# A change to a kernel

A Trainium2 kernel in Tile. Each change is traced through the code before it is run; then its result is given, and at the end why.

## The inputs

From the reference program:

~~~python
D_MODEL = 1024
BATCH = 1
SEQ = 512
DEPTH = 1
HEAD_DIM = 128
HEADS_PER_GROUP = 4
DILATED_GROUPS = ((128, 1), (512, 4), (2048, 16))
N_GROUPS = 3
N_ATTN_HEADS = N_GROUPS * HEADS_PER_GROUP
ATTN_QKV_WIDTH = N_ATTN_HEADS * HEAD_DIM
ATTN_OUT_WIDTH = HEADS_PER_GROUP * HEAD_DIM
BAND_BLOCK = 128
LRU_WIDTH = D_MODEL
LRU_HEADS = 4
LRU_HEAD_DIM = LRU_WIDTH // LRU_HEADS
CONV_WIDTH = 4
LRU_C = 8.0
D_FF = 2816
REL_BUCKETS = 32
REL_MAX_DISTANCE = 2048
NORM_EPS = 1e-6
N_BRANCHES = 2
W_IN_COLS = 3 * ATTN_QKV_WIDTH + 2 * LRU_WIDTH + N_BRANCHES * D_MODEL
kernel_name = "hybrid_dilated_attn_rglru_macaron"
_drawn_inputs = setup_inputs
def setup_inputs(seed: int = 0) -> dict:
    key = jax.random.key(seed)
    ks = jax.random.split(key, 32)
    f32 = jnp.float32
    def w(k, shape, fan_in):
        return jax.random.normal(k, shape, f32) * (fan_in ** -0.5)
    def gain(k):
        return 1.0 + 0.05 * jax.random.normal(k, (DEPTH, D_MODEL), f32)
    a0 = jax.random.uniform(ks[20], (DEPTH, LRU_WIDTH), f32, 0.9, 0.999)
    s = a0 ** (1.0 / LRU_C)
    a_param = jnp.log(s) - jnp.log1p(-s)
    return {
        "x": jax.random.normal(ks[0], (BATCH, SEQ, D_MODEL), f32),
        "ffn1_norm_pre": gain(ks[1]),
        "ffn1_norm_post": gain(ks[2]),
        "ffn1_w_gate": w(ks[3], (DEPTH, D_MODEL, D_FF), D_MODEL),
        "ffn1_w_up": w(ks[4], (DEPTH, D_MODEL, D_FF), D_MODEL),
        "ffn1_w_down": w(ks[5], (DEPTH, D_FF, D_MODEL), D_FF),
        "mix_norm_pre": gain(ks[6]),
        "mix_norm_post": gain(ks[7]),
        "w_in": w(ks[8], (DEPTH, D_MODEL, W_IN_COLS), D_MODEL),
        "rel_bias_table": 0.2 * jax.random.normal(ks[9], (REL_BUCKETS, N_ATTN_HEADS), f32),
        "conv_w": w(ks[10], (DEPTH, CONV_WIDTH, LRU_WIDTH), CONV_WIDTH),
        "conv_b": 0.02 * jax.random.normal(ks[11], (DEPTH, LRU_WIDTH), f32),
        "lru_w_x": w(ks[12], (DEPTH, LRU_HEADS, LRU_HEAD_DIM, LRU_HEAD_DIM), LRU_HEAD_DIM),
        "lru_b_x": 0.02 * jax.random.normal(ks[13], (DEPTH, LRU_HEADS, LRU_HEAD_DIM), f32),
        "lru_w_a": w(ks[14], (DEPTH, LRU_HEADS, LRU_HEAD_DIM, LRU_HEAD_DIM), LRU_HEAD_DIM),
        "lru_b_a": 0.02 * jax.random.normal(ks[15], (DEPTH, LRU_HEADS, LRU_HEAD_DIM), f32),
        "lru_a_param": a_param,
        "w_attn_branch": w(ks[16], (DEPTH, ATTN_OUT_WIDTH, D_MODEL), ATTN_OUT_WIDTH),
        "w_rec_branch": w(ks[17], (DEPTH, LRU_WIDTH, D_MODEL), LRU_WIDTH),
        "w_out": w(ks[18], (DEPTH, D_MODEL, D_MODEL), D_MODEL),
        "ffn2_norm_pre": gain(ks[21]),
        "ffn2_norm_post": gain(ks[22]),
        "ffn2_w_gate": w(ks[23], (DEPTH, D_MODEL, D_FF), D_MODEL),
        "ffn2_w_up": w(ks[24], (DEPTH, D_MODEL, D_FF), D_MODEL),
        "ffn2_w_down": w(ks[25], (DEPTH, D_FF, D_MODEL), D_FF),
    }
def setup_inputs(seed=0):
    import zlib
    import numpy as np
    out = dict(_drawn_inputs(seed))
    spreads = {}
    factors = {'lru_b_x': 8.0, 'lru_b_a': 8.0, 'ffn2_norm_post': 3.566}
    for name, (base, spread) in spreads.items():
        noise = np.random.default_rng([zlib.crc32(name.encode()), seed]).standard_normal(out[name].shape)
        drawn = base * np.exp(spread * noise) if base else spread * noise
        out[name] = __import__('jax').numpy.asarray(drawn.astype(out[name].dtype))
    for name, factor in factors.items():
        out[name] = (out[name] * factor).astype(out[name].dtype)
    return out
~~~

## The kernel

This version passes the check below. Parts that the changes do not touch are left out, as marked.

~~~python
import math
from contextlib import ExitStack
import numpy as np
import concourse.bass as bass
import concourse.tile as tile
from concourse import mybir
from concourse._compat import with_exitstack
F32 = mybir.dt.float32
F32R = mybir.dt.float32r
AF = mybir.ActivationFunctionType
ALU = mybir.AluOpType
AX = mybir.AxisListType
P = 128
T = 512
# ... lines 15 to 21 stand in the diff
HB = 256
RAW_W = 2048
NEG = -1.0e30
AHEAD = 100
EVAC = 200
# ... lines 27 to 41 stand in the diff
            plan.append((("in", 12 + g * 4 + h), 1024))
        plan.append((("in", 24 + h), 1024))
        if h % 2 == 0:
            for g in (1, 2):
                for k4 in range(2):
                    plan.append((("v", g, h // 2, k4), 1024))
    ffn(1)
    del plan[:4]
    for k in range(KC):
        plan.insert(k, (("start", k), 512))
    for h in range(NH):
        qkv(h)
    for c in range(KC):
        plan.append((("in", 52 + c), 1024))
    for m in range(KC):
        plan.append((("attn", m), 512))
    for h in range(NH):
        for c in (2 * h, 2 * h + 1):
            plan.append((("in", 36 + c), 1024))
        for c in (2 * h, 2 * h + 1):
            plan.append((("in", 44 + c), 1024))
        plan.append((("lru", h), 1024))
        for c in GATE1[h]:
            plan.append((("in", 60 + c), 1024))
    for m in range(KC):
        plan.append((("rec", m), 1024))
    for m in range(KC):
        plan.append((("out", m), 1024))
    ffn(2)
    return plan
def stream_groups():
    groups, cur, w = [], [], 0
    for key, width in stream_plan():
        if w + width > RAW_W or (cur and cur[0][0][0] == "start"):
            groups.append(cur)
            cur, w = [], 0
        cur.append((key, w, width))
        w += width
    groups.append(cur)
# ... lines 81 to 83 left out
for _n, _w in (("g1a", 8), ("g1b", 8), ("gma", 8), ("gmb", 8), ("g2a", 8), ("g2b", 8),
               ("cw", 32), ("cb", 8), ("bx", 8), ("ba", 8), ("ap", 8)):
    SMALL[_n] = (_o, _w)
    _o += _w
SMALL_W = _o
CONST_W = 2 * 128 + 4
@with_exitstack
def hybrid_layer(ctx: ExitStack, tc: tile.TileContext, xT: bass.AP, wst: bass.AP, small: bass.AP,
                 consts: bass.AP, bias: bass.AP, out: bass.AP):
# ... lines 93 to 110 stand in the diff
    ident = cst[:, 0:P]
    same = cst[:, P:2 * P]
    msk = cst[:, 2 * P:2 * P + 4]
    DVE.memset(ones, 1.0)
# ... lines 115 to 124 stand in the diff
            w = grp[-1][1] + grp[-1][2]
            raw = wpool.tile([P, RAW_W], F32, name="raw", tag="raw", bufs=2)
            src = bass.AP(tensor=wst.tensor, offset=wst.offset + state["off"], ap=[[w, P], [1, w]])
            nc.sync.dma_start(raw[:, :w], src)
            state["raw"] = raw
            state["off"] += w * P
        k, o, w = grp[i]
        assert k == key, (k, key)
        src = state["raw"][:, o:o + w]
        if i + 1 == len(grp):
# ... lines 135 to 160 stand in the diff
        return wt[:, :n * P].rearrange("p (k c) -> p k c", c=P)
    def split(dh, dl, src):
        ACT.activation(dh, src, AF.Copy)
        DVE.tensor_sub(dl, src, dh.bitcast(F32))
    def acc_ps():
        return psum.tile([P, T], F32, name="acc", tag="acc", bufs=5)
    def aux_ps():
        return psum.tile([P, T], F32, name="aux", tag="aux", bufs=3)
    def tmp(name):
        return tpool.tile([P, T], F32, name=name, tag="t")
    def mm3(ps, wh, wl, xh, xl, first, last):
        PE.matmul(ps, wh, xh, start=first, stop=False)
# ... lines 173 to 193 stand in the diff
    def halves(sl):
        return (sl,) if sl.stop - sl.start == HB else HALVES
    def ntile(name, bufs):
        return npool.tile([P, HB], F32, name=name, tag=name, bufs=bufs)
    def sq_add(acc, src, sl, first, apart=False):
        for s in halves(sl):
            if first:
                ACT.activation(acc[:, s], src(s), AF.Square)
            else:
                q = ntile("sq", 2)
                ACT.activation(q, src(s), AF.Square)
                if apart:
                    return q
                DVE.tensor_add(acc[:, s], acc[:, s], q)
    def rstd(acc, r, sl, extra=None):
        for s in halves(sl):
            ps = aux_ps()[:, :HB]
            PE.matmul(ps, ones, acc[:, s], start=True, stop=extra is None)
            if extra is not None:
                PE.matmul(ps, ones, extra, start=False, stop=True)
            v, y = ntile("v", 2), ntile("y", 2)
            ACT.activation(y, ps, AF.Abs_reciprocal_sqrt, bias=eps, scale=1.0 / D)
            DVE.tensor_scalar(v, ps, 1.0 / D, EPS, op0=ALU.mult, op1=ALU.add)
            DVE.tensor_mul(v, v, y)
            DVE.scalar_tensor_tensor(v, v, -0.5, y, op0=ALU.mult, op1=ALU.mult)
            DVE.scalar_tensor_tensor(r[:, s], v, 1.5, y, op0=ALU.add, op1=ALU.mult)
    def warm(acc):
# ... lines 221 to 241 stand in the diff
        tails = {}
        for m in range(KC - nl):
            ps = acc_ps()
            gemm(ps, fetch(key(m)), x)
            evac(m, ps, FULL)
            sq_add(acc, lambda s: facc[:, m, s], FULL, m == 0)
# ... lines 248 to 254 stand in the diff
                gemm(ps, wts[m - KC + nl], x, sl)
                evac(m, ps, sl)
                last = sq_add(acc, lambda s: facc[:, m, s], sl, m == 0, end and m == KC - 1)
                ACT.activation(facc[:, m, sl], facc[:, m, sl], AF.Copy, scale=gain(gi, m))
                tails[sl.start] = last
                if m == KC - nl and sl.start:
                    rstd(acc, rp, HALVES[0], tails[0])
        for sl in HALVES:
            if sl.start:
                rstd(acc, rp, sl, tails[HB])
            for m in range(KC):
                if m % 2 == 0:
                    residual(rp, m, sl)
                nxt(sl, m)
# ... lines 269 to 314 stand in the diff
    for _ in range(WARM):
        PE.matmul(wu[:, :P], ones, ones, start=True, stop=True)
    wts = fetch_start()
    first = [acc_ps() for _ in range(4)]
    for k in range(KC):
        wh, wl, raw = wts[k]
        pre_norm(u1, "g1a", k, FULL)
# ... lines 322 to 328 stand in the diff
        o, w = SMALL[nm]
        DVE.tensor_scalar(ghalf[:, i * 8:i * 8 + 8], sm[:, o:o + w], 0.5, None, op0=ALU.mult)
    nc.sync.dma_start(cst, consts)
    um = [None]
    r2 = npool.tile([P, T], F32, name="r", tag="r", bufs=2)
# ... lines 334 to 347 stand in the diff
            return ap.rearrange("q (b p r) -> q p b r", b=4, p=4)
        def pbr(ap):
            return ap.rearrange("q (p b r) -> q p b r", p=4, b=4)
        def evac(t, ps, g):
            if g == 0:
                DVE.tensor_mul(nat(t), pbr(ps), pbr(r2))
            else:
                DVE.tensor_mul(t, ps, r2)
        rcol = apool.tile([P, 4], F32, name="rcol")
        vpair = {}
        def values_pair(i):
            for g in (1, 2):
                pss = [acc_ps().rearrange("q (b c) -> q b c", b=2) for _ in range(2)]
                for k4 in range(2):
                    wh, wl = (t.rearrange("p (k c) -> p k c", k=4) for t in fetch(("v", g, i, k4)))
                    for kk in range(4):
                        k = 4 * k4 + kk
                        for b in range(4):
# ... lines 366 to 372 stand in the diff
                    ACT.activation(vpair[g][:, b, :], pss[b // 2][:, b % 2, :], AF.Copy, scale=rcol[:, b:b + 1])
        def qkv(hd, first=None):
            q, k, v, keys = [], [], [], []
            for g in range(NG):
                keys += [("in", g * 4 + hd), ("in", 12 + g * 4 + hd)]
            pss = gemm_first(keys[:4], um) if first else []
            if first:
                pt = aux_ps()
                for b in range(4):
                    PE.transpose(pt[:, b * P:(b + 1) * P], r2[:, b * P:(b + 1) * P], ident)
                ACT.activation(rcol, pt.rearrange("q (b c) -> q b c", b=4)[:, :, 0], AF.Copy)
            for i in range(6):
                if i < len(pss):
# ... lines 386 to 392 stand in the diff
                (q, k)[i % 2].append(t)
            ps = acc_ps()
            gemm(ps, fetch(("in", 24 + hd)), um)
            vn = apool.tile([P, T], F32, name="vn", tag="vn", bufs=1)
            evac(vn, ps, 0)
            pt = aux_ps()
            for b in range(4):
                PE.transpose(pt[:, b * P:(b + 1) * P], vn[:, b * P:(b + 1) * P], ident)
            v0 = apool.tile([P, 4, P], F32, name="v0", tag="v0", bufs=2)
            ACT.activation(v0, pt.rearrange("q (b c) -> q b c", b=4), AF.Copy)
            if hd % 2 == 0:
                values_pair(hd // 2)
            cs = slice(hd % 2 * P, hd % 2 * P + P)
# ... lines 406 to 408 left out
        scale = 1.0 / math.sqrt(P)
        def attend(hd, heads):
            q, k, vt = heads
            bs = apool.tile([P, 512], F32, name="bs", tag="bs", bufs=1)
            nc.sync.dma_start(bs, bias[hd])
            st = apool.tile([P, 2, NG, 4], F32, name="st", tag="st", bufs=2)
            stn = apool.tile([P, 2, 4], F32, name="stn", tag="stn", bufs=2)
            p0 = [facc[:, 0, :], facc[:, 1, :]]
            sp = [aux_ps(), aux_ps()]
            PE.matmul(sp[0][:, 0:128], q[0][:, 0:P], k[0][:, 0:P], start=True, stop=True)
# ... lines 419 to 478 left out
            w0 = apool.tile([P, 4, 1], F32, name="w0", tag="w0", bufs=2)
            exchange(w0, e[:, 0:1, :], 1)
            def transposed(i, blocks):
                ps, o = aux_ps(), 0
                for b in blocks:
                    PE.transpose(ps[:, o:o + P], b, ident)
                    o += P
                t = facc[:, i, :]
                ACT.activation(t[:, :o], ps[:, :o], AF.Copy)
                return t
            pts = []
            for g in (1, 2):
                pv = pg[g - 1]
                DVE.tensor_mul(pv, pv, e[:, g, :, None].to_broadcast([P, 4, P]))
                pts.append(transposed(3 + g, [pv[:, b, :] for b in range(4)]))
            for b in range(4):
                DVE.tensor_scalar(win[b], win[b], w0[:, b, :], None, op0=ALU.mult)
            ta = transposed(6, [p0[0][:, i * P:(i + 1) * P] for i in range(3)])
            tb = transposed(7, [p0[1][:, i * P:(i + 1) * P] for i in range(4)])
            om = aux_ps()
            for g in (1, 2):
                for b in range(4):
                    PE.matmul(om[:, b * P:(b + 1) * P], vt[g][:, b, :], pts[g - 1][:, b * P:(b + 1) * P],
                              start=g == 1 and b == 0, stop=False, skip_group_check=True)
            on = pbr(om)
            for i, (b, j) in enumerate(((0, 0), (1, 0), (1, 1), (2, 1), (2, 2), (3, 2), (3, 3))):
# ... lines 505 to 512 stand in the diff
                qkvs[hd + 1] = qkv(hd + 1)
        apool_cm.__exit__(None, None, None)
        for c in range(KC):
            ps = acc_ps()
            gemm(ps, fetch(("in", 52 + c)), um)
            DVE.tensor_mul(facc[:, c, :], ps, r2)
            ACT.activation(facc[:, c, :], facc[:, c, :], AF.Sigmoid)
        for c in range(KC):
            ps = acc_ps()
            gemm(ps, fetch(("attn", c)), attn)
# ... lines 523 to 529 stand in the diff
        def s8(name):
            return lpool.tile([P, 8], F32, name=name)
        o, w = SMALL["ap"]
        av = sm[:, o:o + w]
        na, ab, ex, zz, z2, po = (s8(n) for n in ("na", "ab", "ex", "zz", "z2", "po"))
        sp4, sp8 = s8("sp4"), s8("sp8")
        DVE.tensor_scalar(na, av, -1.0, None, op0=ALU.mult)
        DVE.tensor_tensor(ab, av, na, op=ALU.min)
        ACT.activation(ex, ab, AF.Exp)
        DVE.tensor_scalar(zz, ex, 2.0, None, op0=ALU.add)
# ... lines 540 to 547 left out
        DVE.tensor_scalar(na, na, 0.0, None, op0=ALU.max)
        DVE.scalar_tensor_tensor(po, po, 2.0, na, op0=ALU.mult, op1=ALU.add)
        DVE.tensor_scalar(sp4, po, 4.0, None, op0=ALU.mult)
        DVE.tensor_scalar(sp8, po, -8.0, None, op0=ALU.mult)
# ... lines 552 to 554 left out
            return ap.rearrange("q (p i) -> q p i", p=4)
        for hd in range(NH):
            xcs, xch, xcl, gel = [], [], [], []
            for j in range(2):
                c = 2 * hd + j
                ps = acc_ps()
                gemm(ps, fetch(("in", 36 + c)), um)
                xr = lpool.tile([P, 3 + T], F32, name="xr", tag="xr", bufs=2)
# ... lines 563 to 569 stand in the diff
                        DVE.scalar_tensor_tensor(xc, xr[:, t:t + T], col("cw", t * 8 + c), xc,
                                                 op0=ALU.mult, op1=ALU.add)
                    split(xh, xl, xc)
                xcs.append(xc)
                xch.append(xh)
                xcl.append(xl)
            for j in range(2):
                c = 2 * hd + j
                ps = acc_ps()
                gemm(ps, fetch(("in", 44 + c)), um)
                ge = lpool.tile([P, T], F32, name="ge", tag="ge", bufs=2)
                with tc.high_priority(offset=EVAC):
                    DVE.tensor_mul(ge, ps, r2)
                ACT.activation(ge, ge, AF.Gelu_apprx_tanh)
                gel.append(ge)
            wh, wl = fetch(("lru", hd))
            a_ = wh.rearrange("p (w i c) -> p w i c", w=2, i=2)
            b_ = wl.rearrange("p (w i c) -> p w i c", w=2, i=2)
            gates = []
            for j in range(2):
                c = 2 * hd + j
                gs = []
                for w, bn in ((1, "ba"), (0, "bx")):
                    ps = aux_ps()
                    for i in range(2):
                        js = slice(j * P, (j + 1) * P)
                        mm3(ps, a_[:, w, i, js], b_[:, w, i, js], xch[i], xcl[i], i == 0, i == 1)
                    g = lpool.tile([P, T], F32, name="gt", tag="gt", bufs=4)
                    ACT.activation(g, ps, AF.Sigmoid, bias=col(bn, c))
                    gs.append(g)
                gates.append(gs)
            for j in range(2):
                c = 2 * hd + j
                ga, gx = gates[j]
                th, r0 = tmp("th"), tmp("r0")
                ACT.activation(th, ga, AF.Tanh, scale=sp4[:, c:c + 1])
                ACT.activation(r0, ga, AF.Exp, scale=sp8[:, c:c + 1])
                ACT.activation(r0, r0, AF.Copy, bias=0.5, scale=0.5)
                DVE.scalar_tensor_tensor(ga, th, 1.0, r0, op0=ALU.add, op1=ALU.mult)
                DVE.scalar_tensor_tensor(r0, ga, 2.0, r0, op0=ALU.subtract, op1=ALU.mult)
                DVE.tensor_mul(ga, th, r0)
                ACT.activation(ga, ga, AF.Copy, bias=1.0, scale=2.0)
                ACT.activation(th, th, AF.Sqrt)
                DVE.scalar_tensor_tensor(th, th, -2.0, r0, op0=ALU.mult, op1=ALU.mult)
                DVE.tensor_mul(gx, gx, xcs[j])
# ... lines 615 to 621 stand in the diff
                with tc.high_priority(offset=EVAC):
# ... lines 623 to 648 stand in the diff
    large = np.minimum(large, 31)
    return np.where(dist < 16, dist, large)
def _bias(table):
    n = np.arange(P)
    off = 4 * (n % 32) + n // 32
    s0 = off[:, None] + P - np.concatenate([off, off + P])[None, :]
    i = np.arange(P)
    s1 = i[:, None] - i[None, :]
# ... lines 657 to 659 left out
    res = np.empty((NH, P, 512), np.float32)
    for hd in range(NH):
        for g, (sl, s, d, m) in enumerate(((slice(0, 256), s0, 1, m0), (slice(256, 384), s1, 4, m1),
                                           (slice(384, 512), s1, 4, m2))):
            vals = table[:, g * 4 + hd][_bucket(np.maximum(s, 0) * d)]
            res[hd, :, sl] = np.where(m, vals, np.float32(NEG))
    return res
def _consts():
    c = np.zeros((P, CONST_W), np.float32)
    c[:, 0:P] = np.eye(P, dtype=np.float32)
    j = np.arange(P)
    c[:, P:2 * P] = j[:, None] % 32 == j[None, :] % 32
    c[j, 2 * P + j // 32] = 1.0
    return c
def _cols(w, c0, n=P):
    return w[:, c0:c0 + n].reshape(-1, P, n).transpose(1, 0, 2)
def _block(key, a):
    kind = key[0]
    if kind in ("gate", "up"):
        return _cols(a[f"ffn{key[1]}_w_{kind}"], key[2] * P)
# ... lines 680 to 685 stand in the diff
        return _cols(a["w_in"][key[3] * 512:(key[3] + 1) * 512], 3072 + key[1] * 512 + key[2] * 256, 256)
    if kind == "start":
        k = key[1]
        rows = slice(k * P, (k + 1) * P)
        return np.stack([a["ffn1_w_" + n][rows, f * P:(f + 1) * P] for f in (0, 1) for n in ("gate", "up")], 1)
    if kind == "lru":
        w = np.stack([a["lru_w_x"][key[1]], a["lru_w_a"][key[1]]])
        return w.reshape(2, 2, P, 256).transpose(2, 0, 1, 3)
    return _cols(a[{"attn": "w_attn_branch", "rec": "w_rec_branch", "out": "w_out"}[kind]], key[1] * P)
def kernel(**inputs):
# ... lines 696 to 698 left out
    x = np.asarray(inputs["x"])[0]
    a = {k: np.asarray(v) for k, v in inputs.items()}
    a = {k: (v if k in ("x", "rel_bias_table") else v[0]) for k, v in a.items()}
    xT = np.ascontiguousarray(x.reshape(P, 4, D).transpose(2, 1, 0).reshape(KC, P, T))
    parts = []
    for grp in stream_groups():
        parts.append(np.concatenate([_block(k, a).reshape(P, w) for k, _, w in grp], axis=1).reshape(-1))
    wst = np.concatenate(parts)
    def cols(v):
        return np.asarray(v).reshape(-1, KC, P).transpose(2, 0, 1).reshape(P, -1)
    small = np.concatenate([cols(a[k]) for k in (
        "ffn1_norm_pre", "ffn1_norm_post", "mix_norm_pre", "mix_norm_post", "ffn2_norm_pre", "ffn2_norm_post",
        "conv_w", "conv_b", "lru_b_x", "lru_b_a", "lru_a_param")], axis=1)
# ... lines 712 to 714 left out
    args = [nc.dram_tensor(n, v.shape, mybir.dt.from_np(v.dtype), kind="ExternalInput").ap()
            for n, v in arrays.items()]
    args.append(nc.dram_tensor("out_0_dram", (KC, P, T), F32, kind="ExternalOutput").ap())
# ... lines 718 to 723 left out
~~~

## The check

Each version is built for the chip and then run in the instruction-level simulator with its race detector on. The run must end, and the outputs must be finite and agree with the reference within bounds. A version can fail by a data race, a semaphore race, a deadlock, NaN or inf, wrong values, a read of memory that it has not written, or a refusal by the build. The simulator fills memory that was never written with NaN and refuses most reads of bytes that still belong to an earlier tile. Tile gives a tile its slot at its first write; tiles of one tag take their slots in the order in which the code first writes them, while other ready work may be reordered; a deadlock over slots is found when the kernel is built.

## Change 1, to the kernel above

~~~diff
--- before.py
+++ after.py
@@ -15,7 +15,8 @@
 D = 1024
 KC = D // P
 NF = 22
-FF_PARTS = ((0, 8), (8, 16), (16, 22))
+FF_PARTS = ((0, 4), (4, 8), (8, 12), (12, 16), (16, 22))
+NSTD = 3
 NG = 3
 NH = 4
 EPS = 1e-6
@@ -27,15 +28,33 @@
 NFIRST = 5
 WARM = 10
 GATE1 = ((), (0, 1), (2, 3), (4, 5, 6, 7))
+def ffn_order():
+    order = [("std", f) for f in range(NSTD)] + [("prep", NSTD)]
+    for a, (f0, f1) in enumerate(FF_PARTS):
+        fs = range(max(f0, NSTD), f1)
+        for i, f in enumerate(fs):
+            if f + 1 < NF:
+                order.append(("prep", f + 1))
+            n = len(fs)
+            ms = range(-(-KC * i // n), -(-KC * (i + 1) // n)) if a else ()
+            order.append(("prod", f, a - 1, tuple(ms)))
+    return order
+def down_width(a):
+    return (FF_PARTS[a][1] - FF_PARTS[a][0]) * P
 def stream_plan():
     plan = []
     def ffn(n):
-        for a, (f0, f1) in enumerate(FF_PARTS):
-            for f in range(f0, f1):
-                plan.append((("gate", n, f), 1024))
-                plan.append((("up", n, f), 1024))
-            for m in range(KC):
-                plan.append((("down", n, a, m), (f1 - f0) * P))
+        for ev in ffn_order():
+            if ev[0] == "std":
+                plan.append((("gate", n, ev[1]), 1024))
+                plan.append((("up", n, ev[1]), 1024))
+            elif ev[0] == "prep":
+                plan.append((("gu", n, ev[1]), 2048))
+            else:
+                for m in ev[3]:
+                    plan.append((("down", n, ev[2], m), down_width(ev[2])))
+        for m in range(KC):
+            plan.append((("down", n, len(FF_PARTS) - 1, m), down_width(len(FF_PARTS) - 1)))
     def qkv(h):
         for g in range(NG):
             plan.append((("in", g * 4 + h), 1024))
@@ -93,18 +112,25 @@
     nc = tc.nc
     DVE, ACT, PE = nc.vector, nc.scalar, nc.tensor
     cpool = ctx.enter_context(tc.tile_pool(name="cpool", bufs=1))
+    bpool = ctx.enter_context(tc.tile_pool(name="bpool", bufs=6))
     wpool = ctx.enter_context(tc.tile_pool(name="wpool", bufs=4))
-    tpool = ctx.enter_context(tc.tile_pool(name="tpool", bufs=5))
+    tpool = ctx.enter_context(tc.tile_pool(name="tpool", bufs=4))
     npool = ctx.enter_context(tc.tile_pool(name="npool", bufs=1))
-    upool = ctx.enter_context(tc.tile_pool(name="upool", bufs=1))
     psum = ctx.enter_context(tc.tile_pool(name="psum", bufs=1, space=bass.MemoryType.PSUM))
+    dpool = ctx.enter_context(tc.tile_pool(name="dpool", bufs=1, space=bass.MemoryType.DRAM))
     sm = cpool.tile([P, SMALL_W], F32, name="sm")
     cst = cpool.tile([P, CONST_W], F32, name="cst")
     ones = cpool.tile([P, P], F32, name="ones")
     eps = cpool.tile([P, 1], F32, name="eps")
-    h = cpool.tile([P, KC, T], F32, name="h")
     facc = cpool.tile([P, KC, T], F32, name="facc")
     ghalf = cpool.tile([P, 16], F32, name="ghalf")
+    hs = {}
+    def new_h():
+        hs["t"] = [bpool.tile([P, 4, T], F32, name="h", tag="b") for _ in range(2)]
+    def hm(m, sl=slice(0, T)):
+        return hs["t"][m // 4][:, m % 4, sl]
+    def hpair(m, sl):
+        return hs["t"][m // 4][:, m % 4:m % 4 + 2, sl]
     def col(name, i):
         o, w = SMALL[name]
         return sm[:, o + i:o + i + 1]
@@ -115,10 +141,7 @@
     DVE.memset(eps, EPS)
     groups = stream_groups()
     state = {"g": 0, "i": 0, "off": 0, "raw": None}
-    def fetch(key, wp=None):
-        with tc.high_priority(offset=AHEAD if wp is None else 0):
-            return fetch_(key, wp)
-    def fetch_(key, wp):
+    def raw_of(key):
         g, i = state["g"], state["i"]
         grp = groups[g]
         if i == 0:
@@ -135,26 +158,34 @@
             state["g"], state["i"] = g + 1, 0
         else:
             state["i"] = i + 1
-        wh, wl = wtile(wp)
-        split(wh[:, :w], wl[:, :w], src)
-        return wh, wl
-    def wtile(wp=None):
-        wp = wp or wpool
-        return wp.tile([P, 1024], F32R, name="wh", tag="wh"), wp.tile([P, 1024], F32R, name="wl", tag="wl")
+        return src
+    def fetch(key, slot=None):
+        with tc.high_priority(offset=AHEAD if slot is None else 0):
+            src = raw_of(key)
+            w = src.shape[-1]
+            t = slot() if slot else w8() if w > 512 else w4()
+            split(t[:, 0, :w], t[:, 1, :w], src)
+            return t[:, 0, :w], t[:, 1, :w]
+    def w8():
+        return wpool.tile([P, 2, 1024], F32R, name="w8", tag="w8", bufs=4)
+    def w4():
+        return wpool.tile([P, 2, 512], F32R, name="w4", tag="w4", bufs=3)
+    def big(shape, dt=F32R):
+        return bpool.tile(shape, dt, name="big", tag="b")
     def fetch_start():
         raws = [wpool.tile([P, RAW_W], F32, name="raw", tag="raw", bufs=2) for _ in range(2)]
         wts = []
         for k in range(KC):
-            nc.sync.dma_start(h[:, k, :], xT[k])
+            nc.sync.dma_start(hm(k), xT[k])
             if k == 0:
                 nc.sync.dma_start(sm, small)
             raw = raws[k // 4][:, (k % 4) * 512:(k % 4) * 512 + 512]
             nc.sync.dma_start(raw, bass.AP(tensor=wst.tensor, offset=wst.offset + k * 512 * P,
                                            ap=[[512, P], [1, 512]]))
             if k % 2 == 0:
-                wt = wtile()
+                wt = w8()
             o = (k % 2) * 512
-            wts.append((wt[0][:, o:o + 512], wt[1][:, o:o + 512], raw))
+            wts.append((wt[:, 0, o:o + 512], wt[:, 1, o:o + 512], raw))
         state["g"], state["off"] = KC, KC * 512 * P
         return wts
     def k128(wt, n=8):
@@ -173,21 +204,24 @@
         PE.matmul(ps, wh, xl, start=False, stop=False)
         PE.matmul(ps, wl, xh, start=False, stop=last)
     class Act:
-        def __init__(self, t, n):
-            self.hi, self.lo, self.n = t[:, :n, :], t[:, n:2 * n, :], n
+        def __init__(self, hi, lo):
+            self.hi, self.lo, self.n = hi, lo, len(hi)
+    def act_big(name):
+        ts = [big([P, 2, 2, T]) for _ in range(4)]
+        return Act([ts[k // 2][:, 0, k % 2, :] for k in range(8)], [ts[k // 2][:, 1, k % 2, :] for k in range(8)])
     def gemm(ps, wt, x, sl=slice(0, T), n=None):
         n = n or x.n
         a, b = k128(wt[0], n), k128(wt[1], n)
         for k in range(n):
-            mm3(ps, a[:, k, :], b[:, k, :], x.hi[:, k, sl], x.lo[:, k, sl], k == 0, k == n - 1)
-    def gemm_first(keys, x, wx=None):
-        wts = [fetch(k, None if i < 4 else wx) for i, k in enumerate(keys)]
+            mm3(ps, a[:, k, :], b[:, k, :], x.hi[k][:, sl], x.lo[k][:, sl], k == 0, k == n - 1)
+    def gemm_first(keys, x, slots=None):
+        wts = [fetch(k, None if i < 4 else slots.pop(0)) for i, k in enumerate(keys)]
         pss = [acc_ps() for _ in keys]
         for sl in HALVES:
             for k in range(x.n):
                 for wt, ps in zip(wts, pss):
-                    mm3(ps[:, sl], k128(wt[0])[:, k, :], k128(wt[1])[:, k, :], x.hi[:, k, sl],
-                        x.lo[:, k, sl], k == 0, k == x.n - 1)
+                    mm3(ps[:, sl], k128(wt[0])[:, k, :], k128(wt[1])[:, k, :], x.hi[k][:, sl],
+                        x.lo[k][:, sl], k == 0, k == x.n - 1)
         return pss
     FULL = slice(0, T)
     HALVES = (slice(0, HB), slice(HB, T))
@@ -221,21 +255,21 @@
         d = cpool.tile([P, 1], F32, name="warm", tag="warm")
         ACT.activation(d, acc[:, 0:1], AF.Abs_reciprocal_sqrt, bias=eps, scale=1.0 / D)
     def pre_norm(x, gname, m, sl):
-        z = h[:, m, sl]
-        ACT.activation(x.hi[:, m, sl], z, AF.Copy, scale=col(gname, m))
-        DVE.scalar_tensor_tensor(x.lo[:, m, sl], z, col(gname, m), x.hi[:, m, sl].bitcast(F32),
+        z = hm(m, sl)
+        ACT.activation(x.hi[m][:, sl], z, AF.Copy, scale=col(gname, m))
+        DVE.scalar_tensor_tensor(x.lo[m][:, sl], z, col(gname, m), x.hi[m][:, sl].bitcast(F32),
                                  op0=ALU.mult, op1=ALU.subtract)
     def pre_rstd(acc, r, sl):
         for m in range(KC):
-            sq_add(acc, lambda s: h[:, m, s], sl, m == 0)
+            sq_add(acc, lambda s: hm(m, s), sl, m == 0)
         rstd(acc, r, sl)
     def gain(gi, m):
         return ghalf[:, gi * 8 + m:gi * 8 + m + 1] if gi is not None else col("gmb", m)
     def residual(rp, m, sl):
-        t = npool.tile([P, 2, HB], F32, name="res", tag="res", bufs=2)
+        t = tpool.tile([P, 2, HB], F32, name="res", tag="t")
         DVE.tensor_mul(t, facc[:, m:m + 2, sl], rp[:, None, sl].to_broadcast([P, 2, HB]))
-        DVE.tensor_add(h[:, m:m + 2, sl], h[:, m:m + 2, sl], t)
-    def last_product(key, x, evac, gi, nxt, then, wx, end=False):
+        DVE.tensor_add(hpair(m, sl), hpair(m, sl), t)
+    def last_product(key, x, evac, gi, nxt, then, slots, end=False):
         acc = npool.tile([P, T], F32, name="acc", tag="acc", bufs=2)
         rp = npool.tile([P, T], F32, name="rp", tag="r", bufs=2)
         nl = 8 if end else 4
@@ -248,7 +282,7 @@
             ACT.activation(facc[:, m, :], facc[:, m, :], AF.Copy, scale=gain(gi, m))
         if nl < 8:
             warm(acc)
-        wts = [fetch(key(m), None if m < 4 else wx) for m in range(KC - nl, KC)]
+        wts = [fetch(key(m), None if m < 4 else slots.pop(0)) for m in range(KC - nl, KC)]
         for sl in HALVES:
             for m in range(KC - nl, KC):
                 ps = acc_ps()[:, :HB]
@@ -269,46 +303,161 @@
         if then:
             for sl in HALVES:
                 then(sl)
-    def ffn(n, x, r, actpool, acttag, first, nxt, then, wx):
-        def act_of(psg, psu, act, j):
+    def x_forms(gname, r, tx):
+        f32 = spool[0]
+        x00, x10 = facc[:, 0:4, 0:HB], facc[:, 4:8, 0:HB]
+        x01, x11 = facc[:, 0:4, HB:T], facc[:, 4:8, HB:T]
+        t = {}
+        def form(name, src, last=False):
+            t[name] = tx.tile([P, 2, 4, HB], F32R, name="tx", tag="tx") if last else big([P, 2, 4, HB])
+            split(t[name][:, 0], t[name][:, 1], src)
+        def scaled():
+            for m in (0, 1, 2, 3, 4, 5, 6, 7):
+                DVE.scalar_tensor_tensor(facc[:, m, :], hm(m), col(gname, m), r, op0=ALU.mult, op1=ALU.mult)
+            form("p1", x00)
+            form("p2", x10)
+        def sums():
+            t1 = f32.tile([P, 4, HB], F32, name="t1", tag="s")
+            DVE.tensor_sub(t1, x00, x01)
+            t2 = f32.tile([P, 4, HB], F32, name="t2", tag="s")
+            DVE.scalar_tensor_tensor(t2, x11, -1.0, t1, op0=ALU.mult, op1=ALU.subtract)
+            form("p6", t2, True)
+            form("p5", t1)
+            DVE.tensor_sub(x01, x11, x01)
+            form("p7", x01)
+            DVE.scalar_tensor_tensor(t2, t2, -1.0, x10, op0=ALU.mult, op1=ALU.subtract)
+            form("p4", t2)
+            form("p3", x11)
+        return t, [scaled, sums]
+    spool = [None]
+    def w_forms(n, f):
+        with tc.high_priority(offset=AHEAD):
+            raw = raw_of(("gu", n, f))
+            u0, u1, g0, g1 = (raw[:, i * 512:(i + 1) * 512] for i in range(4))
+            s12 = spool[0].tile([P, 2, 512], F32, name="s12", tag="s")
+            DVE.tensor_add(s12[:, 1, :], u0, u1)
+            DVE.tensor_add(s12[:, 0, :], s12[:, 1, :], g0)
+            DVE.tensor_add(u0, u0, g0)
+            a, b, c, d = w8(), w8(), w8(), w4()
+            split(a[:, 0, :], a[:, 1, :], raw[:, 1024:2048])
+            DVE.tensor_add(g1, s12[:, 0, :], g1)
+            split(b[:, 0, :], b[:, 1, :], s12.rearrange("p s c -> p (s c)"))
+            split(c[:, 0, :], c[:, 1, :], raw[:, 0:1024])
+            split(d[:, 0, :], d[:, 1, :], g1)
+            lo, hi = slice(0, 512), slice(512, 1024)
+            return {"p1": a[:, :, lo], "p2": a[:, :, hi], "p6": b[:, :, lo], "p5": b[:, :, hi],
+                    "p7": c[:, :, lo], "p4": c[:, :, hi], "p3": d}
+    def ffn(n, x, r, gname, apool, first, nxt, then, slots):
+        tx = apool
+        spool[0] = apool
+        t, steps = x_forms(gname, r, tx)
+        acts = {}
+        def act_at(f):
+            if f // 4 not in acts:
+                at = apool.tile([P, 8, T], F32R, name="act", tag="act", bufs=3)
+                acts[f // 4] = Act([at[:, j, :] for j in range(4)], [at[:, 4 + j, :] for j in range(4)])
+            return acts[f // 4].hi[f % 4], acts[f // 4].lo[f % 4]
+        def part(a):
+            f0, f1 = FF_PARTS[a]
+            his, los = zip(*(act_at(f) for f in range(f0, f1)))
+            return Act(his, los)
+        def std_out(psg, psu, f):
             g, u = tmp("g"), tmp("u")
             DVE.tensor_mul(g, psg, r)
             ACT.activation(g, g, AF.Silu)
             DVE.tensor_mul(u, psu, r)
             DVE.tensor_mul(u, u, g)
-            split(act.hi[:, j, :], act.lo[:, j, :], u)
-        for a, (f0, f1) in enumerate(FF_PARTS):
-            nf = f1 - f0
-            act = Act(actpool.tile([P, 16, T], F32R, name="act", tag=acttag), nf)
-            f = f0
+            split(*act_at(f), u)
+        def product(p, ps, w, start):
+            for k in range(4):
+                ks = slice(k * P, (k + 1) * P)
+                wh, wl, xh, xl = w[p][:, 0, ks], w[p][:, 1, ks], t[p][:, 0, k, :], t[p][:, 1, k, :]
+                PE.matmul(ps, wh, xh, start=start and k == 0, stop=False, skip_group_check=True)
+                PE.matmul(ps, wh, xl, start=False, stop=False, skip_group_check=True)
+                PE.matmul(ps, wl, xh, start=False, stop=k == 3, skip_group_check=True)
+        def down(a, m):
+            ps = acc_ps()
+            gemm(ps, fetch(("down", n, a, m)), part(a))
             if a == 0:
-                keys = [(w, n, i) for i in range(3) for w in ("gate", "up")]
-                pss = first or gemm_first(keys[:NFIRST], x, wx)
-                for j in range(3):
-                    while len(pss) < 2 * j + 2:
-                        pss.append(acc_ps())
-                        gemm(pss[-1], fetch(keys[len(pss) - 1]), x)
-                    act_of(pss[2 * j], pss[2 * j + 1], act, j)
-                f = 3
-            while f < f1:
-                psg, psu = acc_ps(), acc_ps()
-                gemm(psg, fetch(("gate", n, f)), x)
-                gemm(psu, fetch(("up", n, f)), x)
-                act_of(psg, psu, act, f - f0)
-                f += 1
-            if a < 2:
-                for m in range(KC):
-                    ps = acc_ps()
-                    gemm(ps, fetch(("down", n, a, m)), act)
-                    if a == 0:
-                        ACT.activation(facc[:, m, :], ps, AF.Copy)
-                    else:
-                        DVE.tensor_add(facc[:, m, :], ps, facc[:, m, :])
+                ACT.activation(facc[:, m, :], ps, AF.Copy)
             else:
-                def evac(m, ps, sl):
-                    DVE.tensor_add(facc[:, m, sl], ps, facc[:, m, sl])
-                last_product(lambda m: ("down", n, a, m), act, evac, n - 1, nxt, then, wx, n == 2)
-    u1 = Act(upool.tile([P, 16, T], F32R, name="u1", tag="u"), 8)
+                DVE.tensor_add(facc[:, m, :], ps, facc[:, m, :])
+        def copy(ps):
+            c = tpool.tile([P, HB], F32, name="c", tag="c", bufs=6)
+            with tc.high_priority(offset=EVAC):
+                ACT.activation(c, ps, AF.Copy)
+            return c
+        def sum_of(dst, ps, c):
+            with tc.high_priority(offset=EVAC):
+                DVE.tensor_add(dst, ps, c)
+        def prod(f, w, a, ms):
+            ms = list(ms)
+            b, y, z = acc_ps()[:, :HB], acc_ps()[:, :HB], aux_ps()[:, :HB]
+            g, u = tmp("g"), tmp("u")
+            product("p1", b, w, True)
+            c1 = copy(b)
+            product("p2", y, w, True)
+            sum_of(g[:, :HB], y, c1)
+            if ms:
+                down(a, ms.pop(0))
+            product("p6", b, w, False)
+            c6 = copy(b)
+            product("p5", z, w, True)
+            c5 = copy(z)
+            product("p7", b, w, False)
+            c7 = copy(b)
+            with tc.high_priority(offset=EVAC):
+                DVE.tensor_add(u[:, HB:], c7, c5)
+            if ms:
+                down(a, ms.pop(0))
+            product("p4", y, w, True)
+            sum_of(u[:, :HB], y, c7)
+            product("p3", z, w, False)
+            sum_of(g[:, HB:], z, c6)
+            for m in ms:
+                down(a, m)
+            ACT.activation(g, g, AF.Silu)
+            DVE.scalar_tensor_tensor(u, g, -1.0, u, op0=ALU.mult, op1=ALU.mult)
+            split(*act_at(f), u)
+        keys = [(w, n, i) for i in range(NSTD) for w in ("gate", "up")]
+        pss = first or gemm_first(keys[:NFIRST], x, slots)
+        forms = {}
+        for ev in ffn_order():
+            if ev[0] == "std":
+                j = ev[1]
+                while len(pss) < 2 * j + 2:
+                    pss.append(acc_ps())
+                    gemm(pss[-1], fetch(keys[len(pss) - 1]), x)
+                std_out(pss[2 * j], pss[2 * j + 1], j)
+                if j < 2:
+                    steps[j]()
+            elif ev[0] == "prep":
+                forms[ev[1]] = w_forms(n, ev[1])
+            else:
+                prod(ev[1], forms.pop(ev[1]), ev[2], ev[3])
+        def evac(m, ps, sl):
+            DVE.tensor_add(facc[:, m, sl], ps, facc[:, m, sl])
+        a = len(FF_PARTS) - 1
+        return lambda: last_product(lambda m: ("down", n, a, m), part(a), evac, n - 1, nxt, then, slots, n == 2)
+    def act_two(pool):
+        ts = [pool.tile([P, 8, T], F32R, name="act", tag="act", bufs=3) for _ in range(2)]
+        return Act([ts[0][:, k, :] for k in range(8)], [ts[1][:, k, :] for k in range(8)])
+    def spare(pool):
+        def pair():
+            t = pool.tile([P, 8, T], F32R, name="act", tag="act", bufs=3)
+            return [t[:, 4 * i:4 * i + 4, :].rearrange("p (s k) t -> p s (k t)", s=2) for i in range(2)]
+        def one():
+            return pool.tile([P, 2, 4, HB], F32R, name="tx", tag="tx").rearrange("p s k t -> p s (k t)")
+        both = []
+        def of_pair():
+            if not both:
+                both.extend(pair())
+            return both.pop(0)
+        return [of_pair, of_pair, one, w8]
+    ff1 = ExitStack()
+    ap1 = ff1.enter_context(tc.tile_pool(name="act1", bufs=1))
+    new_h()
+    u1 = act_two(ap1)
     acc = npool.tile([P, T], F32, name="acc", tag="acc", bufs=2)
     warm(eps)
     wu = aux_ps()
@@ -322,7 +471,7 @@
         split(wh, wl, raw)
         for j in range(4):
             js = slice(j * P, (j + 1) * P)
-            mm3(first[j], wh[:, js], wl[:, js], u1.hi[:, k, :], u1.lo[:, k, :], k == 0, k == KC - 1)
+            mm3(first[j], wh[:, js], wl[:, js], u1.hi[k], u1.lo[k], k == 0, k == KC - 1)
     r1 = npool.tile([P, T], F32, name="r", tag="r", bufs=2)
     pre_rstd(acc, r1, FULL)
     for i, nm in enumerate(("g1b", "g2b")):
@@ -334,14 +483,19 @@
     acc2 = npool.tile([P, T], F32, name="acc", tag="acc", bufs=2)
     def to_mixer(sl, m):
         if um[0] is None:
-            um[0] = Act(upool.tile([P, 16, T], F32R, name="um", tag="u"), 8)
+            um[0] = act_big("um")
         pre_norm(um[0], "gma", m, sl)
-    with tc.tile_pool(name="act1", bufs=1) as ap1, tc.tile_pool(name="wx1", bufs=4) as wx:
-        ffn(1, u1, r1, ap1, "act1", first, to_mixer, lambda sl: pre_rstd(acc2, r2, sl), wx)
+    end1 = ffn(1, u1, r1, "g1a", ap1, first, to_mixer, lambda sl: pre_rstd(acc2, r2, sl), spare(ap1))
+    new_h()
+    for m in range(KC):
+        nc.gpsimd.dma_start(hm(m), xT[m])
+    end1()
+    ff1.close()
     um = um[0]
     with ExitStack() as mx:
         tpl = mx.enter_context(tc.tile_pool(name="attn_out", bufs=1))
-        attn = Act(tpl.tile([P, 8, T], F32R, name="attn"), 4)
+        attn_t = tpl.tile([P, 8, T], F32R, name="attn")
+        attn = Act([attn_t[:, i, :] for i in range(4)], [attn_t[:, 4 + i, :] for i in range(4)])
         apool_cm = tc.tile_pool(name="attention", bufs=1)
         apool = apool_cm.__enter__()
         def nat(ap):
@@ -366,7 +520,7 @@
                             bl = slice(b * P, (b + 1) * P)
                             o = pss[b // 2][:, b % 2, :]
                             for t, (x, w) in enumerate(((um.hi, wh), (um.hi, wl), (um.lo, wh))):
-                                PE.matmul(o, x[:, k, bl], w[:, kk, :], start=k == 0 and t == 0 and b % 2 == 0,
+                                PE.matmul(o, x[k][:, bl], w[:, kk, :], start=k == 0 and t == 0 and b % 2 == 0,
                                           stop=k == KC - 1 and t == 2, skip_group_check=True)
                 vpair[g] = apool.tile([P, 4, 256], F32, name="vp", tag=f"vp{g}", bufs=1)
                 for b in range(4):
@@ -386,7 +540,7 @@
                     ps = pss[i]
                 else:
                     ps = acc_ps()
-                    gemm(ps, fetch(keys[i], apool if first and i == 4 else None), um)
+                    gemm(ps, fetch(keys[i]), um)
                 nm = "qk"[i % 2]
                 t = apool.tile([P, T], F32, name=nm, tag=nm, bufs=6)
                 evac(t, ps, i // 2)
@@ -505,8 +659,8 @@
                 t = (ta if i < 3 else tb)[:, (i % 3 if i < 3 else i - 3) * P:][:, :P]
                 PE.matmul(on[:, :, b, :], vt[0][:, j, :], t.rearrange("q (p r) -> q p r", p=4),
                           start=False, stop=i == 6, skip_group_check=True)
-            ACT.activation(attn.hi[:, hd, :], om, AF.Copy)
-            DVE.tensor_sub(attn.lo[:, hd, :], om, attn.hi[:, hd, :].bitcast(F32))
+            ACT.activation(attn.hi[hd], om, AF.Copy)
+            DVE.tensor_sub(attn.lo[hd], om, attn.hi[hd].bitcast(F32))
         for hd in range(NH):
             attend(hd, qkvs.pop(hd))
             if hd + 1 < NH:
@@ -523,7 +677,8 @@
             DVE.tensor_mul(facc[:, c, :], ps, facc[:, c, :])
     with ExitStack() as mx:
         rpool = mx.enter_context(tc.tile_pool(name="rec", bufs=1))
-        rec = Act(rpool.tile([P, 16, T], F32R, name="rec"), 8)
+        rec_t = rpool.tile([P, 16, T], F32R, name="rec")
+        rec = Act([rec_t[:, i, :] for i in range(8)], [rec_t[:, 8 + i, :] for i in range(8)])
         sig = rpool.tile([P, KC, T], F32, name="sig")
         lpool_cm = tc.tile_pool(name="lru", bufs=1)
         lpool = lpool_cm.__enter__()
@@ -563,7 +718,7 @@
                 DVE.memset(xr[:, 0:3], 0.0)
                 with tc.high_priority(offset=EVAC):
                     DVE.tensor_mul(ip(xr[:, 3:]), pi(ps), pi(r2))
-                xc, xh, xl = sig[:, c, :], rec.hi[:, c, :], rec.lo[:, c, :]
+                xc, xh, xl = sig[:, c, :], rec.hi[c], rec.lo[c]
                 with tc.high_priority(offset=EVAC):
                     ACT.activation(xc, xr[:, 3:], AF.Identity, bias=col("cb", c), scale=col("cw", 3 * 8 + c))
                     for t in (2, 1, 0):
@@ -615,7 +770,7 @@
                 DVE.tensor_mul(gx, gx, th)
                 DVE.tensor_tensor_scan(th, ga, gx, 0.0, op0=ALU.mult, op1=ALU.add)
                 DVE.tensor_mul(pi(gel[j]), ip(th), pi(gel[j]))
-                split(rec.hi[:, c, :], rec.lo[:, c, :], gel[j])
+                split(rec.hi[c], rec.lo[c], gel[j])
             for c in GATE1[hd]:
                 ps = acc_ps()
                 gemm(ps, fetch(("in", 60 + c)), um)
@@ -623,26 +778,35 @@
                     DVE.tensor_mul(sig[:, c, :], ps, r2)
                 ACT.activation(sig[:, c, :], sig[:, c, :], AF.Sigmoid)
         lpool_cm.__exit__(None, None, None)
-        mg = Act(upool.tile([P, 16, T], F32R, name="mg", tag="u"), 8)
+        mg = act_big("mg")
         for c in range(KC):
             ps = acc_ps()
             gemm(ps, fetch(("rec", c)), rec)
             DVE.tensor_mul(sig[:, c, :], ps, sig[:, c, :])
             DVE.tensor_add(sig[:, c, :], sig[:, c, :], facc[:, c, :])
-            split(mg.hi[:, c, :], mg.lo[:, c, :], sig[:, c, :])
-    u2pool = ctx.enter_context(tc.tile_pool(name="u2pool", bufs=1))
-    u2 = Act(u2pool.tile([P, 16, T], F32R, name="u2"), 8)
+            split(mg.hi[c], mg.lo[c], sig[:, c, :])
+    ap2 = ctx.enter_context(tc.tile_pool(name="act2", bufs=1))
+    u2 = act_two(ap2)
     r3 = npool.tile([P, T], F32, name="r", tag="r", bufs=2)
     acc3 = npool.tile([P, T], F32, name="acc", tag="acc", bufs=2)
-    wx = ctx.enter_context(tc.tile_pool(name="wx2", bufs=4))
     def evac(m, ps, sl):
         ACT.activation(facc[:, m, sl], ps, AF.Copy)
     def to_ffn2(sl, m):
         pre_norm(u2, "g2a", m, sl)
-    last_product(lambda m: ("out", m), mg, evac, None, to_ffn2, lambda sl: pre_rstd(acc3, r3, sl), wx)
+    slots = spare(ap2)
+    last_product(lambda m: ("out", m), mg, evac, None, to_ffn2, lambda sl: pre_rstd(acc3, r3, sl), slots)
+    kept = dpool.tile([2, P, 4 * T], F32, name="kept")
+    for i in range(2):
+        nc.gpsimd.dma_start(kept[i], hs["t"][i].rearrange("p k t -> p (k t)"))
     def to_out(sl, m):
-        nc.sync.dma_start(out[m][:, sl], h[:, m, sl])
-    ffn(2, u2, r3, upool, "u", None, to_out, None, wx)
+        nc.sync.dma_start(out[m][:, sl], hm(m, sl))
+    def wide():
+        return big([P, 2, 1024])
+    end2 = ffn(2, u2, r3, "g2a", ap2, None, to_out, None, [spare(ap2)[2]] + [wide] * 4)
+    new_h()
+    for i in range(2):
+        nc.gpsimd.dma_start(hs["t"][i].rearrange("p k t -> p (k t)"), kept[i])
+    end2()
 def _bucket(dist):
     nf = np.maximum(dist, 1).astype(np.float32)
     large = 16 + (np.log(nf / np.float32(16.0)) / np.float32(math.log(2048 / 16)) * np.float32(16)).astype(np.int32)
@@ -680,6 +844,9 @@
     if kind == "down":
         f0, f1 = FF_PARTS[key[2]]
         return _cols(a[f"ffn{key[1]}_w_down"][f0 * P:f1 * P], key[3] * P)
+    if kind == "gu":
+        u, g = (_cols(a[f"ffn{key[1]}_w_{k}"], key[2] * P) for k in ("up", "gate"))
+        return np.concatenate([u, g], axis=1)
     if kind == "in":
         return _cols(a["w_in"], key[1] * P)
     if kind == "v":
~~~

### Trace

1. The diff, hunk by hunk.
- `FF_PARTS` becomes five parts, and `NSTD = 3` blocks stay ordinary.
- `ffn_order` and `stream_plan` emit "gu" blocks of width 2048 and interleave "down" blocks.
- Pools: `bpool` (tag "b", 6 slots) replaces `h` and `upool`; `tpool` goes to 4 slots; a DRAM `dpool` is added.
- `fetch` uses `w8` (4 slots) and `w4` (3 slots).
- `Act` holds lists of tiles.
- `residual` takes its temporary from tag "t".
- `x_forms`, `w_forms` and `prod` form seven half-size products using tags "tx", "s" and "c".
- `act` has 3 slots; `spare` lends slots to the last product.
- `h` is reloaded from `xT` in the first FFN and from `kept` in the second.
- `_block` gains "gu".

2. Does the stream agree with its readers? The order starts with std 0, 1, 2 and prep 3, then prep 4 and prod 3 (`a` = 0, no downs). Part 1 has f = 4..7 with two `m` each. The last part has n = 6: i = 0 gives m = 0, 1; i = 1 gives m = 2; i = 5 gives m = 7. All eight are covered. `prod` pops `ms` in order and `ffn` walks the same list, so keys agree. `plan[:4]` still removes gate and up of blocks 0 and 1. A "gu" block has up at columns 0..1023 and gate at 1024..2047, as `w_forms` and `_block` both have it. This closes.

3. Is the algebra right? Call the gate halves g0, g1, the up halves u0, u1, and the x quarters x00, x10, x01, x11.
- `b` accumulates p1 = g0·x00, then p6 = (u0+u1+g0)·(x01−x11−x00), then p7 = (g0+u0)·(x11−x01).
- `z` holds p5 = (u0+u1)·(x00−x01), and then adds p3 = (g0+g1+u0+u1)·x11.
- `y` holds p1's partner p2 = g1·x10, then, restarted, p4 = u1·(x00+x11−x01−x10).
- Gate first half: p1+p2. Gate second half: p1+p6+p5+p3. Expanding p1+p6+p5 leaves g0·x01 − g0·x11 − (u0+u1)·x11; adding p3 gives g0·x01 + g1·x11.
- p1+p6+p7 is −u0·x00 + u1·(x01−x11−x00). Adding p4 gives −u0·x00 − u1·x10. Adding p5 instead gives −u0·x01 − u1·x11.
- The factor −1.0 in `scalar_tensor_tensor(u, g, -1.0, u, ...)` restores the sign. The algebra closes.

4. Do the flags keep the sums? Each of `b`, `y`, `z` is its own bank. Only p1, p2, p5 and p4 start a group, and p2 is read before p4 restarts `y`. A matmul without `start` adds where the written-bit is set, as the Trainium skill's PSUM page states, and the ScalarE copies between do not change the bits. This closes. Each VectorE sum has one PSUM input, which is legal.

5. Tag "b", 6 slots of 8 KiB, first FFN: h, h, p1, p2, p5, p7, p4, p3, h, h, then four of `um`. The third pair (p4, p3) needs the old h, whose last reader is `scaled`. The reloaded h needs p1 and p2, free after the last `prod`. `um` takes the four others. Nothing earlier waits on a later one. In the second FFN, p4 and p3 take h's slots after `kept` has been stored. This closes.

6. Tag "act", 3 slots: two hold `u1` and the third holds group 0 (f = 0..3). Group 1 (f = 4) needs `u1`, finished by std 2. Group 3 (f = 12) needs group 0, read by downs at f = 4..7. Groups 4 and 5 need groups 1 and 2, read at f = 8..15. `spare`'s pair takes group 3's slot after f = 21. This closes.

7. Tag "s". The pool is `spool[0] = apool`, and `ap1` is `tc.tile_pool(name="act1", bufs=1)`. Neither tile names its own count:
`t1 = f32.tile([P, 4, HB], F32, name="t1", tag="s")`
`t2 = f32.tile([P, 4, HB], F32, name="t2", tag="s")`.
`s12` in `w_forms` has the same tag and no `bufs` either. So tag "s" has one slot.
By hand: `DVE.tensor_sub(t1, x00, x01)` takes the slot. Next, `DVE.scalar_tensor_tensor(t2, x11, -1.0, t1, ...)` is the first write of t2 and needs a free slot.
Does t1 die before it? No. That instruction reads t1, and `form("p5", t1)` reads t1 again afterwards. The release of t1 depends on all its readers, so the slot frees only after an instruction that needs the slot to run.

8. Could something break that cycle? `sums` is `steps[1]`, called at j = 1 under `if j < 2`, so it is reached. A larger slot count for "s" appears nowhere in the printed lines: `tx` and `s` take the pool's 1, while "act" states `bufs=3`. Reordering cannot help, since t2's writer itself reads t1. `ap2` also has `bufs=1`, so the second FFN would repeat it.

9. Space in the first FFN, in KiB: `bpool` 48, `wpool` 16+32+12 = 60, `tpool` 8+6 = 14, `npool` 14, `cpool` about 18, and `act1` 48+8+4 = 60. The sum is about 214. The LRU phase has those first five (154), `rec` and `sig` 48, and about 16 in `lpool`, about 218. The Trainium skill's SBUF page gives 224 KiB active and about 208 usable after the descriptor scratch. Against 208 the kernel is too large, against 224 it fits. How the builder applies the carveout is not printed, so a refusal for space is a real second candidate.

10. The remaining places, briefly. `copy` uses tag "c" with 6 slots and at most four live per `prod`. `g` and `u` use tag "t" with 4 slots, two per `prod`. `w_forms` takes three `w8` slots and one `w4`; the next block's forms wait for products already issued ahead of them, except that `prep` f+1 precedes `prod` f. Then p1/p2 and p6/p5 of block f+1 wait on block f's tiles, whose readers do not depend on f+1. The in-between "down" fetch takes `w4`, with f's `d`, f+1's `d` and one rotating slot, so it proceeds. This closes.

11. Weighing. The cycle in tag "s" holds on every schedule: t2 cannot be written until t1 is freed, and t1 cannot be freed until t2 is written. It should be found when the kernel is built. The space total is the rival, depending on a limit given only approximately. The forecast is a deadlock over slots at the first `sums`.

Verdict before the run: it deadlocks (chance of passing: 5 in 100).

### Result

The version deadlocked.

~~~text
DeadlockException: Deadlock detected!
Tile raw_588 (needed by I-589, InstDMACopy from kernel.py::151) is waiting for a slot of tag 'raw' (without tag= or offset=, a tile's tag is its name) of pool 'wpool' (bufs=2); all of that tag's slots are held by raw_445, raw_464.
Tile t2_360 (needed by I-361, InstTensorScalarPtr from kernel.py::323) is waiting for a slot of tag 's' of pool 'act1' (bufs=1); all of that tag's slots are held by t1_358.
If the tiles on a line above must be live at the same time, raise bufs= for their tag or give some of them another tag.
  line 885, in kernel: with _tile.TileContext(nc) as tc:
~~~

## Trying a fix

Step 7 found this fault: t1_358 holds the only 's' slot of act1 (bufs=1), and t2_360's writer I-361 reads it. The raw line follows: raw_445 and raw_464 await their s12. The repair can give t1 another home; x00, dead after p1, costs no space.

~~~diff
--- before.py
+++ after.py
@@ -318,10 +318,9 @@
             form("p2", x10)
         def sums():
-            t1 = f32.tile([P, 4, HB], F32, name="t1", tag="s")
-            DVE.tensor_sub(t1, x00, x01)
+            DVE.tensor_sub(x00, x00, x01)
             t2 = f32.tile([P, 4, HB], F32, name="t2", tag="s")
-            DVE.scalar_tensor_tensor(t2, x11, -1.0, t1, op0=ALU.mult, op1=ALU.subtract)
+            DVE.scalar_tensor_tensor(t2, x11, -1.0, x00, op0=ALU.mult, op1=ALU.subtract)
             form("p6", t2, True)
-            form("p5", t1)
+            form("p5", x00)
             DVE.tensor_sub(x01, x11, x01)
             form("p7", x01)
~~~

Tag "s" then carries only t2 and later one s12 at a time, so its single slot suffices and the raw slots drain. The in-place difference follows p1's split, and facc is overwritten by downs only after the forms have read it. No space is added, but the totals of about 214 and 218 KiB remain untested by a finished build, as do the later tag rotations. Passing is more likely than not. Chance of passing: 66 in 100.

The patched version passed the check.

The run confirms that one "s" slot suffices once t1's difference lives in `facc`, and that the build accepts the space totals; the patched version was not run on a chip. The patch cures the fault. It adds one ordering: the subtraction now overwrites x00, so it waits for p1's reads of x00. The try's "dead after p1" is false: `DVE.tensor_sub(x00, x00, x01)` reads x00 once more, and only then is it spare.

## Why change 1 failed

A tile is released only after all its readers, and a tile takes its slot at its first write. Where that write itself reads an earlier tile of the same tag, one slot can serve no order of the work. The rule comes from the stated slot assignment, the code's counts and the message. No printed line of the kernel before the change uses a tag `s`.

On a chip. The build stops while the instructions are being ordered, so no program exists and nothing reaches a chip.

The trace in hindsight. The forecast was right, and by the real cause. Step 7 decided it, and step 8 rightly found no larger count and that the call is reached.

Step 10 is false where it says "p1/p2 and p6/p5 of block f+1 wait on block f's tiles". `w_forms` takes `a`, `b`, `c` from four `w8` slots: block f holds three, so `a` (p1/p2) of f+1 takes the fourth and does not wait on block f. Of f+1's `w8` tiles only `b` (p6/p5) and `c` (p7/p4) wait on block f, for its `a` and `b`.

Step 4 is false where it says "Each VectorE sum has one PSUM input": `DVE.tensor_add(u[:, HB:], c7, c5)` has none, since both are copies in SBUF. No sum has two, so its conclusion of legality stands.

Step 9's doubt about space, which rested on an unprinted limit, is settled: the patched version builds with the same pools and slot counts.

To carry over. When a change adds tiles under one tag that has a single slot, check whether any use of the first tile is, or must wait for, the first write of the second; if so, give the tag a second slot, give one of the tiles another home, or remove that dependence.
